# A change to a kernel

A Trainium2 kernel in Tile. Each change is traced through the code before it is run; then its result is given, and at the end why.

## The inputs

From the reference program:

~~~python
D_MODEL = 1024
BATCH = 1
SEQ = 512
DEPTH = 1
CTX_LEN = 256
GRID_W = 64
MIX_WIDTH = D_MODEL
FOURIER_WIDTH = MIX_WIDTH // 2
LRU_WIDTH = MIX_WIDTH // 2
FOURIER_HEADS = 8
FOURIER_HEAD_DIM = FOURIER_WIDTH // FOURIER_HEADS
LRU_HEADS = 8
LRU_HEAD_DIM = LRU_WIDTH // LRU_HEADS
IN_WIDTH = FOURIER_WIDTH + 2 * LRU_WIDTH
CONV_W = 4
LRU_C = 8.0
PEER_HEADS = 8
PEER_NKEYS = 128
PEER_EXPERTS = PEER_NKEYS * PEER_NKEYS
PEER_KEY_HALF = 128
PEER_TOPK = 16
PEER_CHUNK = 128
N_MOD = 6
EPS = 1e-6
kernel_name = 'hybrid_fnet_rglru_peer_block'
_drawn_inputs = setup_inputs
def setup_inputs(seed: int = 0) -> dict:
    key = jax.random.key(seed)
    ks = jax.random.split(key, 24)
    D = D_MODEL
    def nrm(k, shape, scale):
        return jax.random.normal(k, shape, jnp.float32) * scale
    u = jax.random.uniform(ks[14], (DEPTH, 2, LRU_WIDTH), jnp.float32, minval=0.9, maxval=0.999)
    a0 = u ** (1.0 / LRU_C)
    return {
        'x': nrm(ks[0], (BATCH, SEQ, D), 1.0),
        'c': nrm(ks[1], (BATCH, D), 1.0),
        'ctx': nrm(ks[2], (BATCH, CTX_LEN, D), 1.0),
        'c_ctx': nrm(ks[3], (D,), 1.0),
        'w_mod': nrm(ks[4], (DEPTH, D, N_MOD * D), 0.5 * D ** -0.5),
        'b_mod': nrm(ks[5], (DEPTH, N_MOD * D), 0.02),
        'norm1_g': 1.0 + nrm(ks[6], (DEPTH, D), 0.02),
        'w_in': nrm(ks[7], (DEPTH, D, IN_WIDTH), D ** -0.5),
        'conv_w': nrm(ks[8], (DEPTH, CONV_W, LRU_WIDTH), CONV_W ** -0.5),
        'conv_b': nrm(ks[9], (DEPTH, LRU_WIDTH), 0.02),
        'lru_w_a': nrm(ks[10], (DEPTH, 2, LRU_HEADS, LRU_HEAD_DIM, LRU_HEAD_DIM), LRU_HEAD_DIM ** -0.5),
        'lru_b_a': nrm(ks[11], (DEPTH, 2, LRU_WIDTH), 0.02),
        'lru_w_x': nrm(ks[12], (DEPTH, 2, LRU_HEADS, LRU_HEAD_DIM, LRU_HEAD_DIM), LRU_HEAD_DIM ** -0.5),
        'lru_b_x': nrm(ks[13], (DEPTH, 2, LRU_WIDTH), 0.02),
        'lru_lambda': jnp.log(a0) - jnp.log1p(-a0),
        'fourier_out_g': 1.0 + nrm(ks[15], (DEPTH, FOURIER_WIDTH), 0.02),
        'lru_out_g': 1.0 + nrm(ks[16], (DEPTH, LRU_WIDTH), 0.02),
        'w_out': nrm(ks[17], (DEPTH, MIX_WIDTH, D), MIX_WIDTH ** -0.5),
        'norm2_g': 1.0 + nrm(ks[18], (DEPTH, D), 0.02),
        'peer_w_q': nrm(ks[19], (DEPTH, D, PEER_HEADS * 2 * PEER_KEY_HALF), D ** -0.5),
        'peer_sub_keys': nrm(ks[20], (DEPTH, PEER_HEADS, 2, PEER_NKEYS, PEER_KEY_HALF), PEER_KEY_HALF ** -0.5),
        'peer_u': nrm(ks[21], (DEPTH, PEER_EXPERTS, D), D ** -0.5),
        'peer_v': nrm(ks[22], (DEPTH, PEER_EXPERTS, D), PEER_HEADS ** -0.5),
        'final_norm_g': 1.0 + nrm(ks[23], (D,), 0.02),
    }
def setup_inputs(seed=0):
    import zlib
    import numpy as np
    out = dict(_drawn_inputs(seed))
    spreads = {}
    factors = {'ctx': 3.404,
     'norm1_g': 7.05,
     'conv_b': 7.899,
     'lru_b_a': 27.992,
     'lru_b_x': 24.215,
     'fourier_out_g': 22.073,
     'lru_out_g': 53.708,
     'norm2_g': 28.134,
     'final_norm_g': 25.378}
    for name, (base, spread) in spreads.items():
        noise = np.random.default_rng([zlib.crc32(name.encode()), seed]).standard_normal(out[name].shape)
        drawn = base * np.exp(spread * noise) if base else spread * noise
        out[name] = __import__('jax').numpy.asarray(drawn.astype(out[name].dtype))
    for name, factor in factors.items():
        out[name] = (out[name] * factor).astype(out[name].dtype)
    return out
~~~

## The kernel

This version passes the check below. Parts that the changes do not touch are left out, as marked.

~~~python
import itertools
from contextlib import ExitStack
import numpy as np
import concourse.bass as bass
import concourse.tile as tile
from concourse import mybir
F32 = mybir.dt.float32
F32R = mybir.dt.float32r
F16 = mybir.dt.float16
U32 = mybir.dt.uint32
I32 = mybir.dt.int32
AF = mybir.ActivationFunctionType
ALU = mybir.AluOpType
P = 128
T = 512
C = 256
L = C + T
ND = 8
NB = 4
EPS = 1e-6
GSC = 8192.0
ROWLEN = [16, 8, 5, 4, 3, 2, 2, 2] + [1] * 8
START = [sum(ROWLEN[:r]) for r in range(16)]
NCAND = 50
TC = 16
TG = 128
TD = T - TG
NCH = TD // TC
# ... lines 29 to 42 stand in the diff
    V, S, G, PE = nc.vector, nc.scalar, nc.gpsimd, nc.tensor
    es = ExitStack()
    cpool = es.enter_context(tc.tile_pool(name="const", bufs=1))
    xpool = es.enter_context(tc.tile_pool(name="xres", bufs=1))
    raws = es.enter_context(tc.tile_pool(name="raw", bufs=2))
    wspl = es.enter_context(tc.tile_pool(name="wsplit", bufs=2))
    psum = es.enter_context(tc.tile_pool(name="psum", bufs=1, space=bass.MemoryType.PSUM))
    dpool = es.enter_context(tc.tile_pool(name="dram", bufs=1, space=bass.MemoryType.DRAM))
    def act(o, i, f, bias=None, scale=None, **kw):
        if bias is not None:
            kw["bias"] = bias
        if scale is not None:
            kw["scale"] = scale
        return S.activation(o, i, f, **kw)
    def after(ins, prev, why):
        if prev is not None:
            tc.add_manual_dep(ins, prev.name,
# ... lines 60 to 64 left out
    def in_order(first, engines):
        ins = traced()
        k = next(n for n in reversed(range(len(ins))) if ins[n] is first)
        prev = {}
        for i in list(ins[k:]):
# ... lines 70 to 72 left out
        return ins[-1], prev
    def hold_back(mark, engines):
        at, prev = mark
        ins = traced()
        k = next(n for n in reversed(range(len(ins))) if ins[n] is at)
        for i in list(ins[k + 1:]):
            if i.engine in engines and i.engine in prev:
                after(i, prev[i.engine], "program order")
    def tact(*a, **kw):
        ins = act(*a, **kw).ins
        after(ins, last[0], "activation table order")
        last[0] = ins
    def pst(tag="ps", n=512, dt=F32):
        return psum.tile([P, n], dt, tag=tag, name="ps_" + tag, bufs={"ps": 5, "pm": 1, "pa": 2}[tag])
    def load(ap, st="", cuts=1):
        t = raws.tile([P, 2048], F32, tag="raw" + st, name="raw")
        n = 2048 // cuts
        for c in range(cuts):
            nc.sync.dma_start(t[:, c * n:(c + 1) * n], ap[:, c * n:(c + 1) * n])
        return t
    lo_ins = [None]
    lo_by = [G]
    def split(dst, src, lo_eng=None):
        act(dst[0], src, AF.Copy)
        lo_ins[0] = (lo_eng or V).tensor_tensor(dst[1], src, dst[0].bitcast(F32), op=ALU.subtract).ins
        return dst
    def split_w(raw, h, lo_eng=None, st=""):
        return split((wspl.tile([P, 1024], F32R, tag="whi" + st, name="whi"),
                      wspl.tile([P, 1024], F32R, tag="wlo" + st, name="wlo")),
                     raw[:, h * 1024:(h + 1) * 1024], lo_eng)
    def mm3(ps, a, b, start, stop):
        PE.matmul(ps, a[0], b[0], start=start, stop=False)
        PE.matmul(ps, a[0], b[1], start=False, stop=False)
        PE.matmul(ps, a[1], b[0], start=False, stop=stop)
    def cut(pair, sl):
        return pair[0][:, sl], pair[1][:, sl]
    vec = cpool.tile([P, NV], F32, name="vec")
    first_load = nc.sync.dma_start(vec, vecs).ins
    ones = cpool.tile([P, P], F32, name="ones")
    V.memset(ones, 1.0)
    epst = cpool.tile([P, 1], F32, name="epst")
    V.memset(epst, EPS)
    mods = cpool.tile([P, 48], F32, name="mods")
    modc = cpool.tile([P, 16], F32, name="modc")
    def rsqrt(r, m, ss, n):
        tact(r, ss, AF.Abs_reciprocal_sqrt, bias=epst, scale=1.0 / n)
        V.tensor_scalar(m, ss, 1.0 / n, EPS, op0=ALU.mult, op1=ALU.add)
        V.scalar_tensor_tensor(m, m, -0.5, r, op0=ALU.mult, op1=ALU.mult)
        V.tensor_tensor(m, m, r, op=ALU.mult)
        V.scalar_tensor_tensor(r, m, 1.5, r, op0=ALU.add, op1=ALU.mult)
    x2 = [xpool.tile([P, T], F32, name=f"x{d}") for d in range(ND)]
    rstd2 = xpool.tile([P, T], F32, name="rstd2")
    p1 = ExitStack()
    bp = p1.enter_context(tc.tile_pool(name="b", bufs=NBUF))
    p1c = p1.enter_context(tc.tile_pool(name="p1c", bufs=1))
    def bt(dt=F32, n=L):
        return bp.tile([P, n], dt, tag="b", name="b")
    def bt2(n):
# ... lines 131 to 170 stand in the diff
    start = traced()[-1]
    lam = vec[:, V_LAM:V_LAM + 8]
    sp, e_, s_, q_, z8, n8 = (cpool.tile([P, 8], F32, name=n) for n in ("sp", "e_", "s_", "q_", "z8", "n8"))
    tact(e_, lam, AF.Abs)
# ... lines 175 to 220 stand in the diff
        for d in ds:
            sq = bt()
            act(sq[:, :n], src[d], AF.Square)
            if n == T:
                if d % 2 == 0:
                    even = sq
# ... lines 227 to 284 stand in the diff
        V.tensor_tensor(s_, s_, e_, op=ALU.mult)
        V.tensor_tensor(q_, s_, s_, op=ALU.mult)
        V.memset(sp, 1.0 / 17)
        yield
        for n in (15, 13, 11, 9, 7, 5, 3, 1):
            V.tensor_tensor(sp, sp, q_, op=ALU.mult)
            V.tensor_scalar(sp, sp, 1.0 / n, None, op0=ALU.add)
            if n in (11, 5):
                yield
        V.tensor_tensor(sp, sp, s_, op=ALU.mult)
        V.tensor_scalar(e_, lam, -1.0, 0.0, op0=ALU.mult, op1=ALU.max)
        V.scalar_tensor_tensor(sp, sp, 2.0, e_, op0=ALU.mult, op1=ALU.add)
# ... lines 297 to 307 stand in the diff
    for n in range(2):
        pad = p1c.tile([P, 259 + 8 * 67], F32, name=f"pad{n}")
        G.memset(pad, 0.0)
        pads.append(pad)
    def u_evac(k, psc, psx):
        pad = pads[k % 2]
        act(pad[:, 2:258], psc[:, :C], AF.Copy)
        act(pad[:, 259:].rearrange("p (r w) -> p r w", r=8)[:, :, 2:66],
            psx.rearrange("p (r w) -> p r w", r=8), AF.Copy)
    def conv(k):
        pad = pads[k % 2]
        pc = pad[:, :259]
        px = pad[:, 259:].rearrange("p (r w) -> p r w", r=8)
        y = bt()
        yc = y[:, :C]
        yx = y[:, C:].rearrange("p (r w) -> p r w", r=8)
        for j in range(4):
            cw = vec[:, V_CW + 4 * j + k:V_CW + 4 * j + k + 1]
            cb = vec[:, V_CB + k:V_CB + k + 1]
            if j == 0:
                V.tensor_scalar(yc, pc[:, 0:C], cw, cb, op0=ALU.mult, op1=ALU.add)
                V.tensor_scalar(yx, px[:, :, 0:64], cw, cb, op0=ALU.mult, op1=ALU.add)
            else:
                V.scalar_tensor_tensor(yc, pc[:, j:j + C], cw, yc, op0=ALU.mult, op1=ALU.add)
                V.scalar_tensor_tensor(yx, px[:, :, j:j + 64], cw, yx, op0=ALU.mult, op1=ALU.add)
        if "y" in dbg:
            nc.sync.dma_start(dbg["y"][k], y)
        ys[k] = (y, bt2(L))
    def y_split(k):
        split(ys[k][1], ys[k][0])
# ... lines 338 to 341 left out
    def gates(k):
        w, h = k // 2, k % 2
        y, yp = ys[k]
        for dr in range(2):
            gt = []
            for g in range(2):
                o = ((dr * 2 + g) * 2 + h) * P
                a = cut(gp[w], slice(o, o + P))
                psc = pst()
                psx = pst()
                mm3(psc[:, :C], a, cut(yp, slice(0, C)), True, True)
                mm3(psx, a, cut(yp, slice(C, L)), True, True)
                r = bt()
                o = (V_BA if g == 0 else V_BX) + 4 * dr + k
                tact(r[:, :C], psc[:, :C], AF.Sigmoid, bias=vec[:, o:o + 1])
                tact(r[:, C:], psx, AF.Sigmoid, bias=vec[:, o:o + 1])
                gt.append(r)
            G.tensor_tensor(gt[1], gt[1], y, op=ALU.mult)
            rr[k, dr], xx[k, dr] = gt
    aa = {}
    def decays(ks):
        for k in ks:
            for dr in range(2):
                o = 4 * dr + k
                r = rr[k, dr]
                a = aa[k, dr] = bt()
                tact(a, r, AF.Exp, scale=n8[:, o:o + 1])
                tact(r, r, AF.Tanh, scale=z8[:, o:o + 1])
                a2 = bt()
                G.tensor_tensor(a2, a, a, op=ALU.mult)
                V.scalar_tensor_tensor(r, a2, 1.0, r, op0=ALU.add, op1=ALU.mult)
    def scans(ks):
        for k in ks:
            for dr in range(2):
                r, xi, a = rr[k, dr], xx[k, dr], aa[k, dr]
                tact(r, r, AF.Sqrt)
                V.tensor_tensor(xi, xi, r, op=ALU.mult)
                if dr == 0:
                    V.tensor_tensor_scan(r, a, xi, 0.0, op0=ALU.mult, op1=ALU.add)
                    hsum.append(r)
                else:
                    V.tensor_tensor_scan(r[:, C - 1::-1], a[:, C - 1::-1], xi[:, C - 1::-1], 0.0,
                                         op0=ALU.mult, op1=ALU.add)
                    V.tensor_tensor_scan(r[:, L - 1:C - 1:-1], a[:, L - 1:C - 1:-1], xi[:, L - 1:C - 1:-1],
                                         r[:, 0:1], op0=ALU.mult, op1=ALU.add)
                    G.tensor_tensor(hsum[-1][:, C:], hsum[-1][:, C:], r[:, C:], op=ALU.add)
    c64_sb = p1c.tile([P, 2, 2, P], F32R, name="c64_sb")
    G.dma_start(c64_sb, c64)
    gel = []
    rawg = {}
    wpg = {}
    def gate_weights(k):
        w, h = k // 2, k % 2
        if h == 0:
            rawg[0] = load(wg[w], "U")
        wpg[k] = split_w(rawg[0], h, V, "U")
    def gate_branch(k):
# ... lines 399 to 405 stand in the diff
        pss = (pst(), pst())
        for d in range(ND):
            a = cut(wpu1[k % 2], slice(d * P, (d + 1) * P))
# ... lines 409 to 423 stand in the diff
    gp[0] = split_w(graw, 0)
    conv(0)
    y_split(0)
    u_block(2)
    gate_weights(0)
    conv(1)
    gates(0)
    y_split(1)
    conv(2)
    mod_cols(0)
    u_block(3)
    gate_weights(1)
    gates(1)
    y_split(2)
    conv(3)
    mod_cols(1)
# ... lines 440 to 445 left out
    gp[1] = split_w(graw, 1)
    scans([0, 1])
    mod_cols(2)
# ... lines 449 to 451 left out
    mod_cols(3)
    fps = [pst() for _ in range(4)]
    rawf = [load(wf[w]) for w in range(2)]
    def f_weights(k):
        return split_w(rawf[k // 2], k % 2)
    def f_mm(k, wp):
        for e in range(2):
            d = 2 * k + e
            b = cut(wp, slice(e * 512, (e + 1) * 512))
            for t4 in range(4):
                mm3(fps[t4], cut(hx[d], slice(C + t4 * P, C + (t4 + 1) * P)), b, d == 0, d == ND - 1)
    f0 = f_weights(0)
    f1 = f_weights(1)
    mod_cols(4, "U")
    mod_cols(5, "U")
# ... lines 467 to 471 left out
    f_mm(1, f1)
    mod_cols(6, "U")
    f1 = f_weights(3)
    scans([2])
    f_mm(2, f0)
    f_mm(3, f1)
    raw = load(dft, "U")
    dsb = [split_w(raw, s, V, "U") for s in range(2)]
    rawo = [load(wo[w]) for w in range(2)]
    def out_weights(k):
        wp = split_w(rawo[k // 2], k % 2, V, ("", "U")[k // 2 % 2])
        if k % 2 and k < 4:
            rawo.append(load(wo[2 + k // 2]))
        return wp
# ... lines 486 to 494 stand in the diff
            for t4 in range(4):
                a = cut(fs[t4], slice(k * P, (k + 1) * P))
                mm3(ps[:, s * 256:(s + 1) * 256], a, cut(dsb[s], slice(t4 * 256, (t4 + 1) * 256)), t4 == 0, t4 == 3)
        return split(bt2(512), ps)
    def dft_head(k, ab):
        pA = pst("pa")
        pB = pst("pa")
        mm3(pA[:, :258], (c64_sb[:, 0, 0], c64_sb[:, 0, 1]), cut(ab, slice(0, 258)), True, True)
        mm3(pB[:, :256], (c64_sb[:, 1, 0], c64_sb[:, 1, 1]), cut(ab, slice(256, 512)), True, True)
        bs = bt(F32, 256)
        act(bs, pB[:, :256], AF.Copy)
        Y = bt(F32, 512)
        act(Y[:, 0:257:256], pA[:, 0:257:256], AF.Copy)
        V.tensor_tensor(Y[:, 1:256], pA[:, 1:256], bs[:, 1:256], op=ALU.subtract)
        V.tensor_tensor(Y[:, 511:256:-1], pA[:, 1:256], bs[:, 1:256], op=ALU.add)
        if "fm" in dbg:
            nc.sync.dma_start(dbg["fm"][k], Y)
        return Y
    def scaled_split(src, col):
        hi, lo = bt2(512)
        act(hi, src, AF.Copy, scale=col)
        V.scalar_tensor_tensor(lo, src, col, hi.bitcast(F32), op0=ALU.mult, op1=ALU.subtract)
        return hi, lo
    def dft_out(k, Y):
        Ys.append(scaled_split(Y, vec[:, V_FG + k:V_FG + k + 1]))
    def dft_sum(k, Y):
        act(Y, Y, AF.Square)
        if k:
            G.tensor_tensor(Y0, Y0, Y, op=ALU.add)
    def rec_out(k):
        rx = hsum[k][:, C:]
        V.tensor_tensor(rx, rx, gel[k], op=ALU.mult)
        if "rx" in dbg:
            nc.sync.dma_start(dbg["rx"][k], rx)
        sq = sqr if k == 0 else bt(F32, 512)
        act(sq, rx, AF.Square)
        if k:
            G.tensor_tensor(sqr, sqr, sq, op=ALU.add)
    for k in range(NB):
        tact(gel[k], gel[k], AF.Gelu_apprx_tanh)
    ab0 = dft_seq(0)
    ab1 = dft_seq(1)
    sqr = bt(F32, 512)
# ... lines 538 to 553 stand in the diff
    dft_out(3, Y3)
    wpo[2] = out_weights(2)
    wpo[3] = out_weights(3)
    dft_sum(1, Y1)
    dft_sum(2, Y2)
    dft_sum(3, Y3)
    mr = []
    def rec_norm(k):
        rx = hsum[k][:, C:]
        G.tensor_tensor(rx, rx, r, op=ALU.mult)
        mr.append(scaled_split(rx, vec[:, V_LG + k:V_LG + k + 1]))
    def out_mm(k, wp, ms):
        pss = []
        for e in range(2):
            ps = pst("ps")
            for c in range(NB):
                o = (e * 4 + c) * P
                mm3(ps, cut(wp, slice(o, o + P)), ms[c], c == 0, c == NB - 1)
            pss.append(ps)
        return pss
    def out_add(k, pss, r=None):
        for e in range(2):
            d = 2 * (k % 4) + e
            if r is None:
                V.scalar_tensor_tensor(x2[d], pss[e], mods[:, 16 + d:17 + d], x2[d], op0=ALU.mult, op1=ALU.add)
            else:
                t = bt(F32, 512)
# ... lines 581 to 603 stand in the diff
            rsqrt(rF, bt(F32, 512), ssf, 512)
            r = bt(F32, 512)
            rsqrt(r, bt(F32, 512), ssr, 512)
        out_add(k, pss, rF if k < 4 else None)
        if k > 4:
            x2_sums(k - 5)
        if k + 4 < 8:
            wpo[k + 4] = out_weights(k + 4)
        if 0 < k < 3:
            rec_norm(2 * k - 2)
            rec_norm(2 * k - 1)
# ... lines 615 to 622 stand in the diff
            nc.sync.dma_start(dbg["x2"][d], x2[d])
    hold_back(opened, (S.engine, V.engine, PE.engine))
    p1.close()
    if "stop1" in dbg:
        for d in range(ND):
            nc.sync.dma_start(out[d], x2[d])
        es.close()
        return
    hp = es.enter_context(tc.tile_pool(name="h2", bufs=1))
    ap_ = es.enter_context(tc.tile_pool(name="acts", bufs=3))
    pt0 = ExitStack()
    tp = pt0.enter_context(tc.tile_pool(name="tmp", bufs=4))
    A2 = hp.tile([P, ND], F32, name="A2")
    V.tensor_scalar(A2, mods[:, 32:40], 1.0, None, op0=ALU.add)
    V.tensor_tensor(A2, A2, vec[:, V_N2:V_N2 + 8], op=ALU.mult)
    eyeR = hp.tile([P, P], F32R, name="eyeR")
    G.dma_start(eyeR, eye)
    def tmp():
        return tp.tile([P, T], F32, tag="sq", name="sq")
    h2 = []
    for d in range(ND):
        xn = tmp()
        hi, lo = hp.tile([P, T], F32R, name=f"h2h{d}"), hp.tile([P, T], F32R, name=f"h2l{d}")
        shift = mods[:, 24 + d:25 + d]
        V.scalar_tensor_tensor(xn, x2[d], A2[:, d:d + 1], rstd2, op0=ALU.mult, op1=ALU.mult)
        act(hi, xn, AF.Identity, bias=shift)
        V.scalar_tensor_tensor(lo, xn, shift, hi.bitcast(F32), op0=ALU.add, op1=ALU.subtract)
        h2.append((hi, lo))
# ... lines 651 to 659 left out
    qp = pq.enter_context(tc.tile_pool(name="q", bufs=2))
    def transposed(n):
        return tpool.tile([P, T], F16, name=n)
    posT, i1T, i2T, ghT, glT = (transposed(n) for n in ("posT", "i1T", "i2T", "ghT", "glT"))
    M = qp.tile([P, 4, 2, 8, 16], F32, name="M", bufs=1)
    I = qp.tile([P, 4, 2, 8, 16], U32, name="I", bufs=1)
    SC = qp.tile([P, 4, 8, 16], F32, name="SC", bufs=1)
    PO = qp.tile([P, 4, 8, 16], U32, name="PO", bufs=1)
    def top16(src, n, vals, idx):
        V.max(vals[:, 0:8], src)
        V.max_index(idx[:, 0:8], vals[:, 0:8], src)
        rest = qp.tile([P, n], F32, tag=f"rest{n}", name="rest")
        V.match_replace(rest, vals[:, 0:8], src, -3.4e38)
        V.max(vals[:, 8:16], rest)
        V.max_index(idx[:, 8:16], vals[:, 8:16], rest)
    def scores(h, p, kp, qT):
        sc = qp.tile([P, T], F32, tag="sc", name="sc")
        for b in range(2):
            ps = pst().rearrange("p (t c) -> p t c", t=2)
            for t in range(2):
                a = cut(qT, slice((2 * b + t) * P, (2 * b + t + 1) * P))
                PE.matmul(ps[:, t], a[0], kp[:, p].rearrange("p c k -> p (c k)"), start=True, stop=False)
                PE.matmul(ps[:, t, :P], a[1], kp[:, p, 0], start=False, stop=True)
            sc2 = qp.tile([P, 2, 256], F32, tag="sc2", name="sc2")
            act(sc2, ps, AF.Copy)
            G.tensor_tensor(sc[:, b * 256:(b + 1) * 256].rearrange("p (t k) -> p t k", t=2),
                            sc2[:, :, :P], sc2[:, :, P:], op=ALU.add)
        for t4 in range(4):
            top16(sc[:, t4 * P:(t4 + 1) * P], P, M[:, t4, p, h], I[:, t4, p, h])
# ... lines 689 to 693 left out
        for a in range(8):
            n = ROWLEN[a]
            V.tensor_tensor(cand[:, :, START[a]:START[a] + n], s2[:, :, 0:n],
                            s1[:, :, a:a + 1].to_broadcast([P, 4, n]), op=ALU.add)
        V.tensor_tensor(cand[:, :, 42:50], s1[:, :, 8:16], s2[:, :, 0:1].to_broadcast([P, 4, 8]), op=ALU.add)
        for t4 in range(4):
            top16(cand[:, t4], NCAND, SC[:, t4, h], PO[:, t4, h])
    def turn(n):
        return ("", "U")[n % 2]
    def act_tile():
        return ap_.tile([P, JG // 2, TD], F32, tag="act", name="act")
    def steps_a(g, lo_eng, done):
        for w in range(JG // 2):
            raw = load(u[g * (JG // 2) + w], "U" if lo_eng else turn(w))
            for h in range(2):
                wp = split_w(raw, h, lo_by[0] if lo_eng else None, "U" if lo_eng else turn(h))
                ps = pst("pa")
                for d in range(ND):
                    mm3(ps[:, :TD], cut(wp, slice(d * P, (d + 1) * P)), cut(h2[d], slice(TG, T)),
# ... lines 713 to 722 left out
    spilled = itertools.chain.from_iterable(steps_a(g, G, spill) for g in range(NSP))
    late = None
    for h in range(8):
        raw = load(wq[h])
        kraw = qp.tile([P, 256], F32, tag="kraw", name="kraw")
        nc.sync.dma_start(kraw, keys[h])
        kp = qp.tile([P, 2, 2, P], F32R, tag="kp", name="kp")
        split((kp[:, :, 0], kp[:, :, 1]), kraw.rearrange("p (s k) -> p s k", s=2), G)
        for p in range(2):
            wp = split_w(raw, p, G)
            ps = pst()
            for d in range(ND):
                mm3(ps, cut(wp, slice(d * P, (d + 1) * P)), h2[d], d == 0, d == ND - 1)
            qT = split((qp.tile([P, T], F32R, tag="qhi", name="qhi"),
                        qp.tile([P, T], F32R, tag="qlo", name="qlo")), ps)
# ... lines 738 to 746 left out
    V.tensor_tensor(EX, SCv, SCv[:, :, 0:1].to_broadcast([P, 32, 16]), op=ALU.subtract)
    act(EX, EX, AF.Exp)
    V.tensor_reduce(Z, EX, axis=mybir.AxisListType.X, op=ALU.add)
# ... lines 750 to 755 left out
    V.tensor_tensor(GL, EXv, GH, op=ALU.subtract)
# ... lines 757 to 764 left out
    r1T = qp.tile([P, T], F16, name="r1T", bufs=1)
    r2T = qp.tile([P, T], F16, name="r2T", bufs=1)
    for dst, src in ((posT, lambda a: PH[:, a]), (r1T, lambda a: IH[:, a, 0]), (r2T, lambda a: IH[:, a, 1]),
                     (ghT, lambda a: GH[:, a]), (glT, lambda a: GL[:, a])):
        ps = pst()
        for a in range(4):
            PE.matmul(ps[:, a * P:(a + 1) * P], src(a), ident, start=True, stop=True)
        act(dst, ps, AF.Copy)
    def gather_idx(dst, rT, base, terms, cond, op):
        acc = pst("pm")
        n = len(terms)
        todo = []
        def add(k, t):
            PE.matmul(acc, ident, t, start=(k == 0), stop=(k == n - 1))
        for k, (c, thr) in enumerate(terms):
            if c is None:
                PE.matmul(acc, selt[:, base + k], rT, start=(k == 0), stop=(k == n - 1))
                continue
            ps = pst()
            PE.matmul(ps, selt[:, base + k], rT, start=True, stop=True)
            t = qp.tile([P, T], F16, tag="lk", name="lk", bufs=3)
            V.scalar_tensor_tensor(t, cond, float(thr), ps, op0=op, op1=ALU.mult)
            todo.append((k, t))
            if len(todo) > 2:
                add(*todo.pop(0))
            if k % 4 == 3:
                next(spilled)
        for z in todo:
            add(*z)
        act(dst, acc, AF.Copy)
    gather_idx(i1T, r1T, 0, [(None, 0)] + [(1, START[a]) for a in range(1, 16)], posT, ALU.is_ge)
    bT = qp.tile([P, T], F16, name="bT", bufs=1)
    V.tensor_scalar(bT, posT, 40.0, None, op0=ALU.subtract)
    V.scalar_tensor_tensor(bT, posT, 42.0, bT, op0=ALU.is_ge, op1=ALU.mult)
    V.tensor_tensor(bT, posT, bT, op=ALU.subtract)
# ... lines 800 to 802 left out
        V.tensor_tensor(bT, bT, m, op=ALU.subtract)
# ... lines 804 to 814 left out
    iof = raws.tile([P, P, 2], F32, tag="raw", name="iof")
    G.iota(iof, pattern=[[1, P], [0, 2]], base=0, channel_multiplier=0, allow_small_or_imprecise_dtypes=True)
# ... lines 817 to 821 left out
    for ch in range(NCH):
        sl = slice(TG + ch * TC, TG + (ch + 1) * TC)
# ... lines 824 to 829 left out
        V.tensor_tensor(X0, iob, row(i1T), op=ALU.is_equal)
        V.tensor_tensor(Y0, iob, row(i2T), op=ALU.is_equal)
        V.tensor_tensor(Y1, Y0, row(ghT), op=ALU.mult)
        V.tensor_tensor(Y2, Y0, row(glT), op=ALU.mult)
# ... lines 834 to 844 left out
    for _ in spilled:
        pass
    po.close()
    pt.close()
    wpool = es.enter_context(tc.tile_pool(name="wts", bufs=NW))
    gpool = es.enter_context(tc.tile_pool(name="gts", bufs=2))
    rp = es.enter_context(tc.tile_pool(name="rows", bufs=3))
    class Weights:
        def __init__(self, g, at=None):
# ... lines 854 to 869 left out
        def make(self):
            j = len(self.ws)
            if j < JG:
                if self.n == j:
                    self.mul()
                self.ws.append(split((wpool.tile([P, TD], F32R, tag="wh", name="wh"),
                                      wpool.tile([P, TD], F32R, tag="wl", name="wl")),
                                     self.at[j // 4][:, j % 4]))
    def phase_v(g, cur, nxt=None):
# ... lines 879 to 881 left out
        for w in range(4):
            raw = load(v[4 * g + w], turn(w))
            for h in range(2):
                d = 2 * w + h
                wp = split_w(raw, h, None, turn(h))
                ps = pst()
                for j in range(JG):
                    mm3(ps[:, :TD], cut(wp, slice(j * P, (j + 1) * P)), ws[j], j == 0, j == JG - 1)
                xd = x2[d][:, TG:]
                V.scalar_tensor_tensor(xd, ps[:, :TD], mods[:, 40 + d:41 + d], xd, op0=ALU.mult, op1=ALU.add)
                if g == order[-1]:
                    sq = sum_squares(oacc, d, slice(TG, T), TD)
# ... lines 894 to 897 left out
        return sq if g == order[-1] else None
# ... lines 899 to 901 left out
    for z in range(2):
        ps = pst()
        for k in range(4):
            d = 4 * z + k
            o = ps[:, k * P:(k + 1) * P]
            PE.matmul(o, h2[d][0][:, 0:P], eyeR, start=True, stop=False)
            PE.matmul(o, h2[d][1][:, 0:P], eyeR, start=False, stop=True)
        act(hrow[:, z * 512:(z + 1) * 512], ps, AF.Copy)
# ... lines 910 to 912 left out
    def fetch(tab, s):
        t = rp.tile([P, 1024], F32, tag="row", name="row")
        G.indirect_dma_start(out=t[:TG], out_offset=None, in_=tab,
                                   in_offset=bass.IndirectOffsetOnAxis(ap=eidx[:TG, s:s + 1], axis=0))
        return t[:TG]
    def row_u(s):
        t = fetch(urow, s)
        ins = V.scalar_tensor_tensor(t, t, 1.0, hrow[:TG], op0=ALU.mult, op1=ALU.mult,
                                     accum_out=dots[:TG, s:s + 1])
        after(ins.ins, pace[0], "rows spread over the groups")
# ... lines 923 to 927 left out
    def row_v(s):
        t = fetch(vrow, s)
        o = oacc[:TG]
        if s == 0:
            ins = V.tensor_scalar(o, t, gw[:TG, s:s + 1], None, op0=ALU.mult)
        else:
            ins = V.scalar_tensor_tensor(o, t, gw[:TG, s:s + 1], o, op0=ALU.mult, op1=ALU.add)
        after(ins.ins, pace[0], "rows spread over the groups")
# ... lines 936 to 943 left out
    def sum_squares(acc, d, sl, n):
        sq = tmp2()[:, :n] if d else acc[:, :n]
        act(sq, x2[d][:, sl], AF.Square)
        if 0 < d < ND - 1:
            G.tensor_tensor(acc[:, :n], acc[:, :n], sq, op=ALU.add)
        return sq
    def finish(acc, sq, sl, n):
        ss = pst("pa")
        PE.matmul(ss[:, :n], ones, acc[:, :n], start=True, stop=False)
        PE.matmul(ss[:, :n], ones, sq, start=False, stop=True)
        m = tmp2()
        r = tmp2()
        for d in (1, 3, 5):
            act(x2[d][:, sl], x2[d][:, sl], AF.Copy, scale=vec[:, V_FN + d:V_FN + d + 1])
        rsqrt(r[:, :n], m[:, :n], ss[:, :n], 1024)
        for d in range(ND):
            xd = x2[d][:, sl]
            if d in (1, 3, 5):
                G.tensor_tensor(xd, xd, r[:, :n], op=ALU.mult)
            else:
                V.scalar_tensor_tensor(xd, xd, vec[:, V_FN + d:V_FN + d + 1], r[:, :n], op0=ALU.mult, op1=ALU.mult)
            nc.sync.dma_start(out[d][:, sl], xd)
    def rows_done():
        oh = rp.tile([P, 1024], F32R, tag="row", name="row")
        ol = rp.tile([P, 1024], F32R, tag="row", name="row")
        split((oh, ol), oacc)
        for d in range(ND):
            ps = pst()
            PE.matmul(ps[:, :TG], oh[:, d * P:(d + 1) * P], eyeR[:, :TG], start=True, stop=False)
            PE.matmul(ps[:, :TG], ol[:, d * P:(d + 1) * P], eyeR[:, :TG], start=False, stop=True)
            xd = x2[d][:, :TG]
            V.scalar_tensor_tensor(xd, ps[:, :TG], mods[:, 40 + d:41 + d], xd, op0=ALU.mult, op1=ALU.add)
            sq = sum_squares(hrow, d, slice(0, TG), TG)
        finish(hrow, sq, slice(0, TG), TG)
# ... lines 978 to 981 left out
    for n in share:
        place.append(place[-1] + n)
# ... lines 984 to 993 left out
    def phase_a(g, cur=None):
        at = []
        for _ in steps_a(g, None, lambda g, z, t: at.append(t)):
# ... lines 997 to 1001 left out
    for g in order:
# ... lines 1003 to 1005 left out
            nxt = Weights((g + 1) % NG) if g != order[-1] else None
        sq = phase_v(g, cur, nxt)
        cur = nxt
    finish(oacc, sq, slice(TG, T), TD)
    es.close()
def r12(a):
    a = np.ascontiguousarray(a, dtype=np.float32)
    b = a.view(np.uint32).astype(np.uint64)
    b = (b + 0x7FF + ((b >> 12) & 1)) & 0xFFFFF000
    return b.astype(np.uint32).view(np.float32)
def hilo(c):
    hi = r12(c.astype(np.float32))
    return hi, r12((c - hi.astype(np.float64)).astype(np.float32))
def prep(i):
# ... lines 1020 to 1034 stand in the diff
    a["wu"] = st(w[:, 512:1024])
    a["wg"] = st(w[:, 1024:])
    gt = np.zeros((P, 2, 2, 2, 2, P), np.float32)
    for g, n in enumerate(("lru_w_a", "lru_w_x")):
        z = i[n][0].reshape(2, 2, 2, 2, 64, 64)
        for s in range(2):
            gt[64 * s:64 * s + 64, :, :, g, :, 64 * s:64 * s + 64] = z[:, :, :, s].transpose(3, 1, 0, 2, 4)
    a["wgate"] = gt.reshape(P, 2048)
    a["wo"] = (i["w_out"][0].reshape(2, 4, P, 2, 4, P).transpose(0, 3, 2, 4, 1, 5)
               .reshape(4, P, 2048))
    a["wq"] = i["peer_w_q"][0].reshape(ND, P, 8, 2, P).transpose(2, 1, 3, 0, 4).reshape(8, P, 2048)
    a["keys"] = i["peer_sub_keys"][0].transpose(0, 3, 1, 2).reshape(8, P, 256)
    a["u"] = i["peer_u"][0].reshape(P, 64, 2, ND, P).transpose(1, 4, 2, 3, 0).reshape(64, P, 2048)
    a["v"] = (i["peer_v"][0].reshape(P, NG, JG, 4, 2, P).transpose(1, 3, 0, 4, 2, 5)
              .reshape(NG * 4, P, 2048))
    a["urow"] = i["peer_u"][0]
    a["vrow"] = i["peer_v"][0]
    t = np.arange(T)[:, None]
    k = np.arange(256)[None]
    ang = 2 * np.pi * ((t * k) % T) / T
    z = np.stack([np.cos(ang), np.sin(ang)]).astype(np.float32)
    z[1, :, 0] = 1.0 - 2.0 * (np.arange(T) % 2)
    a["dft"] = z.reshape(2, 4, P, 256).transpose(2, 0, 1, 3).reshape(P, 2048)
    m = np.arange(64)
    ang = 2 * np.pi * ((m[:, None] * m[None]) % 64) / 64
    nrm = 1.0 / np.sqrt(512.0 * 64.0)
    bd = np.zeros((2, P, P))
    for s in range(2):
        bd[0, 64 * s:64 * s + 64, 64 * s:64 * s + 64] = np.cos(ang) * nrm
        bd[1, 64 * s:64 * s + 64, 64 * s:64 * s + 64] = np.sin(ang) * nrm
    a["c64"] = np.stack([np.stack(hilo(bd[0])), np.stack(hilo(bd[1]))]).transpose(2, 0, 1, 3)
    a["sel"] = consts_sel()
    a["eye"] = np.eye(P, dtype=np.float32)
    return {n: np.ascontiguousarray(z) for n, z in a.items()}
def consts_sel():
    s = np.zeros((16, P, P), np.float32)
    for a in range(16):
        for h in range(8):
# ... lines 1073 to 1079 stand in the diff
    import concourse.tile as _tile
    from concourse import mybir as _mybir
    from concourse.bass_utils import run_bass_kernel_spmd as _run
    arr = prep({k: np.asarray(z) for k, z in inputs.items()})
    nc = _bacc.Bacc("TRN2", target_bir_lowering=False, num_devices=1)
    args = [nc.dram_tensor(n, arr[n].shape, _mybir.dt.from_np(arr[n].dtype), kind="ExternalInput").ap()
            for n in NAMES]
    o = nc.dram_tensor("out", (ND, P, T), F32, kind="ExternalOutput").ap()
    with _tile.TileContext(nc) as tc:
        build(tc, *args, o)
    r = _run(nc, [arr], core_ids=[0])
    return np.ascontiguousarray(r.results[0]["out"].reshape(1024, T).T)[None]
~~~

## The check

Each version is built for the chip and then run in the instruction-level simulator with its race detector on. The run must end, and the outputs must be finite and agree with the reference within bounds. A version can fail by a data race, a semaphore race, a deadlock, NaN or inf, wrong values, a read of memory that it has not written, or a refusal by the build. The simulator fills memory that was never written with NaN and refuses most reads of bytes that still belong to an earlier tile. Tile gives a tile its slot at its first write; tiles of one tag take their slots in the order in which the code first writes them, while other ready work may be reordered; a deadlock over slots is found when the kernel is built. The race detector takes semaphore waits and drains, with what follows from them, as order. Queue order serves between TensorE's matmuls and transposes, except in the row-tile case below; on another engine it does not order a compute instruction's write after an earlier compute instruction's read, whatever the distance. It also counts as data races, when nothing orders them, two engines on one PSUM bank and 32-partition quadrant, reads included; two matmuls from different row tiles of one tiling mode into one bank and quadrant; and two Pool instructions in which different Q7 cores both read or both write the same 16 partitions, the cores being counted from each operand's start partition. A wait on an engine's compute instruction covers its earlier compute instructions. Most reads of SBUF or PSUM bytes last written under another tensor's name are refused, padding included.

## Change 1, to the kernel above

~~~diff
--- before.py
+++ after.py
@@ -29,14 +29,14 @@
 NSP = 5
 JG = 8
 NG = P // JG
-V_BMOD, V_N1, V_N2, V_FN, V_CW, V_CB, V_BA, V_BX, V_LAM, V_FG, V_LG = (
-    0, 48, 56, 64, 72, 88, 92, 100, 108, 116, 120)
-NV = 124
+V_BMOD, V_N1, V_N2, V_FN, V_CW, V_CB, V_BA, V_BX, V_LAM, V_FG, V_LG, V_SEL = (
+    0, 48, 56, 64, 72, 88, 92, 100, 108, 116, 120, 124)
+NV = 132
 NBUF = 35
 NACT = 20
 NW = 8
 RA, RV, RS = 15, 13, 11
-def build(tc, xT, ctxT, c2, c2t, vecs, wm, wsh_d, wu, wf, wg, wgate, wo, wq, keys, u, v, urow, vrow,
+def build(tc, xT, ctxT, c2t, vecs, wm, wu, wf, wg, wgate, wo, wq, keys, u, v, urow, vrow,
           dft, c64, sel, eye, out, dbg=None):
     nc = tc.nc
     dbg = dbg or {}
@@ -131,40 +131,22 @@
         return bt(F32R, n), bt(F32R, n)
     cc = cpool.tile([P, ND, 2], F32, name="cc")
     nc.sync.dma_start(cc, c2t)
-    sil = [p1c.tile([P, 1024], F32, name="sil"), p1c.tile([P, 1024], F32, tag="t4k", name="t4k")]
-    for z in range(2):
-        nc.sync.dma_start(sil[z], bass.AP(tensor=c2.tensor, offset=c2.offset + z * 1024, ap=[[0, P], [1, 1024]]))
-    i2 = cpool.tile([2, 2], F32, name="i2")
-    nc.sync.dma_start(i2, eye[0:2, 0:2])
+    gel2 = p1c.tile([P, 1024], F32, name="gel2")
+    cc32 = cpool.tile([P, ND, 32], F32, name="cc32")
+    V.memset(cc32, 0.0)
     xn = [bt() for d in range(ND)]
-    wsc = {}
-    def load_sc(w):
-        if w < 2:
-            t = load(wm[w], "U")
-            wsc[2 * w], wsc[2 * w + 1] = t[:, :1024], t[:, 1024:]
-        else:
-            for b, tag in enumerate(("whiU", "wloU")):
-                t = wsc[2 * w + b] = wspl.tile([P, 1024], F32, tag=tag, name=tag)
-                nc.sync.dma_start(t, wm[w, :, b * 1024:(b + 1) * 1024])
-    wsh = {}
-    def load_sh(n, ds):
-        for d in ds:
-            wsh[d, n] = bt(F32, 512)
-            nc.sync.dma_start(wsh[d, n], wsh_d[d, n])
-    load_sc(0)
-    load_sc(1)
-    for d in range(4):
+    rawm = {}
+    def mod_load(n, st=""):
+        rawm[n] = load(wm[n // 8, n % 8], st)
+    for d in range(ND):
         nc.sync.dma_start(x2[d], xT[d])
-    load_sc(2)
-    for d in range(4, ND):
-        nc.sync.dma_start(x2[d], xT[d])
-    load_sc(3)
-    load_sh(0, range(4))
+    for n in range(4):
+        mod_load(n, ("", "U")[n % 2])
     for d in range(ND):
         nc.sync.dma_start(xn[d][:, :C], ctxT[d])
-    load_sh(0, range(4, ND))
+    for n in range(4, 8):
+        mod_load(n, ("", "U")[n % 2])
     rawu = {0: load(wu[0], cuts=2)}
-    load_sh(1, range(ND))
     rawu[1] = load(wu[1], "U")
     graw = load(wgate)
     in_order(first_load, (nc.sync.engine,))
@@ -175,46 +157,28 @@
     tact(e_, e_, AF.Exp, scale=-1.0)
     sg = cpool.tile([P, ND, 2], F32, name="sg")
     tact(sg, cc, AF.Sigmoid)
-    V.tensor_tensor(cc, cc, sg, op=ALU.mult)
-    for z in range(2):
-        for q in range(2):
-            sg = bt(F32, 512)
-            o = sil[z][:, q * 512:(q + 1) * 512]
-            tact(sg, o, AF.Sigmoid)
-            V.tensor_tensor(o, o, sg, op=ALU.mult)
-    def mod_dot(dst, wt, z):
-        junk = p1c.tile([P, 1024], mybir.dt.bfloat16, tag="junk", name="junk")
-        return V.scalar_tensor_tensor(junk, wt, 1.0, sil[z], op0=ALU.mult, op1=ALU.mult, accum_out=dst).ins
-    def mod_bias(a, b):
-        V.tensor_tensor(mods[:, a:b], mods[:, a:b], vec[:, V_BMOD + a:V_BMOD + b], op=ALU.add)
-    def sc_dots(w):
-        for k in (2 * w, 2 * w + 1):
-            mod_dot(mods[:, 8 + k:9 + k], wsc[k], 0)
-            tag = ("whi", "wlo")[k % 2]
-            pr = wspl.tile([P, 1024], F32, tag=tag, name=tag)
-            G.tensor_tensor(pr, wsc[k], sil[1], op=ALU.mult)
-            prods.append((pr, modc[:, 8 + k:9 + k]))
-    prods = []
-    def sc_sums(n):
-        for _ in range(n):
-            pr, dst = prods.pop(0)
-            act(pr, pr, AF.Copy, accum_out=dst)
-    shp = [pst("pa"), pst("pa")]
-    shr = [bt(F32, 512), bt(F32, 512)]
-    shT = pst("pm", 16)
-    shv = shT.rearrange("p (d z) -> p z d", z=2)
+    V.tensor_tensor(cc32[:, :, 0:2], cc, sg, op=ALU.mult)
+    modp = {}
+    def mod_mm(n):
+        m, d = n // 8, n % 8
+        if d == 0:
+            modp[m] = pst("pm")
+        t = rawm.pop(n)
+        for j in range(4):
+            PE.matmul(modp[m][32 * j:32 * j + 32], cc32[:, d], t[:, j * 512:(j + 1) * 512],
+                      start=(d == 0), stop=(d == ND - 1))
+    def mod_out(m):
+        sb = bt(F32, 512)
+        act(sb, modp[m], AF.Copy)
+        pT = pst("pa", 32)
+        for b in range(4):
+            PE.matmul(pT[:, 8 * b:8 * b + 8], sb[:, b * P:(b + 1) * P], vec[:, V_SEL:V_SEL + 8], start=True, stop=True)
+        pv = pT.rearrange("p (b j z) -> p z j b", b=4, j=4)
+        for z, mm in enumerate((mods, modc)[:2 if m == 0 else 1]):
+            sl = slice(16 * m, 16 * m + 16)
+            V.tensor_tensor(mm[:, sl].rearrange("p (j b) -> p j b", j=4), pv[:, z],
+                            vec[:, V_BMOD + 16 * m:V_BMOD + 16 * m + 16].rearrange("p (j b) -> p j b", j=4), op=ALU.add)
     hx = []
-    def shift_mm(n, ds):
-        for d in ds:
-            PE.matmul(shp[n][:2], cc[:, d, :], wsh[d, n], start=(d == 0), stop=(d == ND - 1))
-        if d == ND - 1:
-            act(shr[n][:2], shp[n][:2], AF.Copy)
-    def shift_cols(n):
-        for d in range(4 * n, 4 * n + 4):
-            PE.matmul(shT[:, 2 * d:2 * d + 2], shr[n][:2, d % 4 * P:(d % 4 + 1) * P], i2, start=True, stop=True)
-        sl = slice(4 * n, 4 * n + 4)
-        for z, mm in enumerate((mods, modc)):
-            V.tensor_tensor(mm[:, sl], shv[:, z, sl], vec[:, V_BMOD + 4 * n:V_BMOD + 4 * n + 4], op=ALU.add)
     rstd = bt()
     m = bt()
     def mean_squares(src, n, ss, ds):
@@ -227,58 +191,44 @@
                     continue
                 V.tensor_tensor(sq[:, :n], sq[:, :n], even[:, :n], op=ALU.add)
             PE.matmul(ss[:, :n], ones, sq[:, :n], start=(d < 2 if n == T else d == 0), stop=(d == ND - 1))
-    def norm1(eng, d, src, sl):
-        eng.tensor_tensor(xn[d][:, sl], src, rstd[:, sl], op=ALU.mult)
     sx, sc = slice(C, L), slice(0, C)
     ssx, ssc = pst(), pst()[:, :C]
-    sc_dots(0)
-    sc_dots(1)
-    mean_squares(x2, T, ssx, range(4))
-    sc_sums(2)
-    sc_dots(2)
-    mean_squares(x2, T, ssx, range(4, ND))
-    sc_sums(2)
+    mean_squares(x2, T, ssx, range(ND))
     rsqrt(rstd[:, sx], m[:, sx], ssx, 1024)
-    shift_mm(0, range(4))
-    sc_sums(2)
-    sc_dots(3)
-    for d in range(4):
-        norm1(V, d, x2[d], sx)
-        norm1(G, 4 + d, x2[4 + d], sx)
+    for n in range(3):
+        mod_mm(n)
     mean_squares([xn[d][:, sc] for d in range(ND)], C, ssc, range(ND))
-    sc_sums(2)
     rsqrt(rstd[:, sc], m[:, sc], ssc, 1024)
-    shift_mm(0, range(4, ND))
+    for n in range(3, 8):
+        mod_mm(n)
+    mod_out(0)
     A1 = cpool.tile([P, 2, ND], F32, name="A1")
     for z, mm in enumerate((mods, modc)):
-        V.tensor_tensor(mm[:, 8:16], mm[:, 8:16], vec[:, V_BMOD + 8:V_BMOD + 16], op=ALU.add)
         V.scalar_tensor_tensor(A1[:, z], mm[:, 8:16], 1.0, vec[:, V_N1:V_N1 + 8], op0=ALU.add, op1=ALU.mult)
-    for d in range(4):
-        norm1(V, d, xn[d][:, sc], sc)
-        norm1(G, 4 + d, xn[4 + d][:, sc], sc)
-    shift_cols(0)
-    def make_hx(d):
-        act(xn[d][:, :C], xn[d][:, :C], AF.Identity, bias=modc[:, d:d + 1], scale=A1[:, 1, d:d + 1])
-        act(xn[d][:, C:], xn[d][:, C:], AF.Identity, bias=mods[:, d:d + 1], scale=A1[:, 0, d:d + 1])
-        hx.append(split(bt2(L), xn[d]))
-        if "hx" in dbg:
-            nc.sync.dma_start(dbg["hx"][d], xn[d])
+    def hx_norm(d):
+        hx.append(bt2(L))
+        for z, src, sl, mm in ((1, xn[d][:, sc], sc, modc), (0, x2[d], sx, mods)):
+            V.scalar_tensor_tensor(xn[d][:, sl], src, A1[:, z, d:d + 1], rstd[:, sl], op0=ALU.mult, op1=ALU.mult)
+            act(hx[d][0][:, sl], xn[d][:, sl], AF.Identity, bias=mm[:, d:d + 1])
+    def hx_low(d):
+        for sl, mm in ((sc, modc), (sx, mods)):
+            V.scalar_tensor_tensor(hx[d][1][:, sl], xn[d][:, sl], mm[:, d:d + 1], hx[d][0][:, sl].bitcast(F32),
+                                   op0=ALU.add, op1=ALU.subtract)
     pss0 = [(pst(), pst()) for h in range(2)]
     def u_mm(pss, wps, d):
         for h in range(2):
             a = cut(wps[h], slice(d * P, (d + 1) * P))
             mm3(pss[h][0][:, :C], a, cut(hx[d], slice(0, C)), d == 0, d == ND - 1)
             mm3(pss[h][1], a, cut(hx[d], slice(C, L)), d == 0, d == ND - 1)
+    hx_norm(0)
     wpu = [split_w(rawu[0], 0)]
-    make_hx(0)
-    wpu.append(split_w(rawu[0], 1, G))
-    for d in range(1, 4):
-        make_hx(d)
-    shift_mm(1, range(4))
+    hx_norm(1)
+    hx_low(0)
+    wpu.append(split_w(rawu[0], 1))
+    hx_norm(2)
+    hx_low(1)
     u_mm(pss0, wpu, 0)
-    shift_mm(1, range(4, ND))
     u_mm(pss0, wpu, 1)
-    shift_cols(1)
     def decay_rates():
         V.tensor_scalar(s_, e_, 2.0, None, op0=ALU.add)
         V.reciprocal(s_, s_)
@@ -297,11 +247,15 @@
         V.tensor_scalar(z8, sp, 8.0, None, op0=ALU.mult)
         V.tensor_scalar(n8, sp, -8.0, None, op0=ALU.mult)
     decay = decay_rates()
-    for d in range(4, ND):
-        make_hx(d)
+    for d in range(3, ND):
+        hx_norm(d)
+        hx_low(d - 1)
         next(decay, None)
-    for d in range(2, ND):
-        u_mm(pss0, wpu, d)
+        u_mm(pss0, wpu, d - 1)
+    hx_low(ND - 1)
+    u_mm(pss0, wpu, ND - 1)
+    for _ in decay:
+        pass
     wpu1 = [split_w(rawu[1], h, V, "U") for h in range(2)]
     opened = in_order(start, (PE.engine, S.engine, V.engine))
     pads = []
@@ -399,7 +353,7 @@
         ps = pst("pa")
         for d in range(ND):
             mm3(ps, cut(wpg[k], slice(d * P, (d + 1) * P)), cut(hx[d], slice(C, L)), d == 0, d == ND - 1)
-        t = sil[1][:, k * 512:(k + 1) * 512] if k < 2 else bt(F32, 512)
+        t = gel2[:, k * 512:(k + 1) * 512] if k < 2 else bt(F32, 512)
         act(t, ps, AF.Copy)
         gel.append(t)
     def u_block(k):
@@ -409,15 +363,12 @@
             mm3(pss[0][:, :C], a, cut(hx[d], slice(0, C)), d == 0, d == ND - 1)
             mm3(pss[1], a, cut(hx[d], slice(C, L)), d == 0, d == ND - 1)
         u_evac(k, *pss)
-    rawm = {}
-    def mod_col(k, st="U"):
-        w, b = k // 2, k % 2
-        if b == 0:
-            rawm[0] = load(wm[4 + w], st)
-        mod_dot(mods[:, 16 + k:17 + k], rawm[0][:, b * 1024:(b + 1) * 1024], 0)
     def mod_cols(w, st=""):
-        mod_col(2 * w, st)
-        mod_col(2 * w + 1, st)
+        mod_load(8 + w, st)
+        if w:
+            mod_mm(7 + w)
+        if w == 8:
+            mod_out(1)
     start = traced()[-1]
     u_evac(0, *pss0[0])
     u_evac(1, *pss0[1])
@@ -486,9 +437,7 @@
     fs = [split(bt2(512), fps[t4]) for t4 in range(4)]
     scans([3])
     wpo = {k: out_weights(k) for k in range(2)}
-    mod_bias(16, 24)
     Ys = []
-    ssf = pst("pm")
     def dft_seq(k):
         ps = pst()
         for s in range(2):
@@ -538,16 +487,14 @@
     for k in range(NB):
         rec_out(k)
     Y0 = dft_head(0, ab0)
-    mod_col(14)
+    mod_cols(7)
     ab0 = dft_seq(2)
-    mod_col(15)
     Y1 = dft_head(1, ab1)
     dft_out(0, Y0)
     ab1 = dft_seq(3)
-    mod_col(16)
     Y2 = dft_head(2, ab0)
     dft_out(1, Y1)
-    mod_col(17)
+    mod_cols(8)
     Y3 = dft_head(3, ab1)
     dft_out(2, Y2)
     dft_sum(0, Y0)
@@ -581,23 +528,25 @@
                 V.scalar_tensor_tensor(t, pss[e], mods[:, 16 + d:17 + d], r, op0=ALU.mult, op1=ALU.mult)
                 G.tensor_tensor(x2[d], x2[d], t, op=ALU.add)
     sq2 = bt(F32, 512)
-    ss2 = pst("pa")
+    ss2 = []
     def x2_sums(k):
+        if k == 3:
+            ss2.append(pst("pa"))
         for e in range(2):
             d = 2 * k + e
             sq = bt(F32, 512) if d else sq2
             act(sq, x2[d], AF.Square)
             if d == ND - 1:
-                PE.matmul(ss2, ones, sq, start=False, stop=True)
+                PE.matmul(ss2[0], ones, sq, start=False, stop=True)
             elif d == ND - 2:
-                PE.matmul(ss2, ones, sq2, start=True, stop=False)
-                PE.matmul(ss2, ones, sq, start=False, stop=False)
+                PE.matmul(ss2[0], ones, sq2, start=True, stop=False)
+                PE.matmul(ss2[0], ones, sq, start=False, stop=False)
             elif d:
                 G.tensor_tensor(sq2, sq2, sq, op=ALU.add)
     for k in range(8):
         pss = out_mm(k, wpo[k], Ys if k < 4 else mr)
         if k == 0:
-            ssr = pst("pa")
+            ssf, ssr = pst("pa"), pst("pa")
             PE.matmul(ssf, ones, Y0, start=True, stop=True)
             PE.matmul(ssr, ones, sqr, start=True, stop=True)
             rF = bt(F32, 512)
@@ -615,8 +564,9 @@
         if k < 7:
             mod_cols(9 + k, "U")
     x2_sums(3)
-    rsqrt(rstd2, bt(F32, 512), ss2, 1024)
-    mod_bias(24, 48)
+    rsqrt(rstd2, bt(F32, 512), ss2[0], 1024)
+    mod_mm(23)
+    mod_out(2)
     in_order(start, (PE.engine, S.engine, V.engine))
     if "x2" in dbg:
         for d in range(ND):
@@ -1020,15 +970,14 @@
     a = {}
     a["xT"] = i["x"][0].T.reshape(ND, P, T)
     a["ctxT"] = i["ctx"][0].T.reshape(ND, P, C)
-    a["c2"] = np.stack([i["c"][0], i["c_ctx"]])
     cols = lambda z: z.reshape(-1, P).T
     a["vecs"] = np.concatenate([cols(z) for z in (
         i["b_mod"][0], i["norm1_g"][0], i["norm2_g"][0], i["final_norm_g"], i["conv_w"][0],
         i["conv_b"][0], i["lru_b_a"][0], i["lru_b_x"][0], i["lru_lambda"][0],
-        i["fourier_out_g"][0], i["lru_out_g"][0])], 1)
-    a["c2t"] = a["c2"].reshape(2, ND, P).transpose(2, 1, 0)
-    a["wm"] = i["w_mod"][0][:, 1024:].reshape(1024, 20, 2, P).transpose(1, 3, 2, 0).reshape(20, P, 2048)
-    a["wsh"] = i["w_mod"][0][:, :1024].reshape(ND, P, 2, 512).transpose(0, 2, 1, 3)
+        i["fourier_out_g"][0], i["lru_out_g"][0])]
+                               + [np.eye(P, dtype=np.float32).reshape(P, 4, 32)[:, :, :2].reshape(P, 8)], 1)
+    a["c2t"] = np.stack([i["c"][0], i["c_ctx"]]).reshape(2, ND, P).transpose(2, 1, 0)
+    a["wm"] = i["w_mod"][0].reshape(ND, P, 3, 2048).transpose(2, 0, 1, 3)
     w = i["w_in"][0]
     st = lambda m: m.reshape(ND, P, 2, 2, P).transpose(2, 1, 3, 0, 4).reshape(2, P, 2048)
     a["wf"] = w[:, :512].reshape(2, 4, P, 512).transpose(0, 2, 1, 3).reshape(2, P, 2048)
@@ -1073,7 +1022,7 @@
             s[a, h * 16 + a, h * 16:h * 16 + 16] = 1
     z = np.concatenate([s[:1], s[1:] - s[:-1], s, np.eye(P, dtype=np.float32)[None]])
     return z.transpose(1, 0, 2).astype(np.float16)
-NAMES = ["xT", "ctxT", "c2", "c2t", "vecs", "wm", "wsh", "wu", "wf", "wg", "wgate", "wo", "wq", "keys",
+NAMES = ["xT", "ctxT", "c2t", "vecs", "wm", "wu", "wf", "wg", "wgate", "wo", "wq", "keys",
          "u", "v", "urow", "vrow", "dft", "c64", "sel", "eye"]
 def kernel(**inputs):
     import concourse.bacc as _bacc
~~~

### Trace

1. Hunks in order.
- Header: `V_SEL`=124, `NV`=132; `c2`, `wsh_d` dropped from `build`.
- Opening: `sil`, `i2`, `wsc`, `wsh` removed; `gel2` [P,1024] and `cc32` [P,8,32] added; `mod_load(n)` loads `wm[n//8, n%8]` into tag `raw` or `rawU`.
- Modulation: `mod_mm` writes tag `pm` at partitions 32j; `mod_out` uses one `bt` tile and a `pa` tile of 32 columns.
- Norm: `hx_norm` and `hx_low` replace `norm1` and `make_hx`; the `u_mm` calls are interleaved.
- `gate_branch`: `gel2` takes the place of `sil[1]`.
- `mod_cols(w, st="")`: loads 8+w, multiplies 7+w, and calls `mod_out(1)` at w==8.
- `ssf` moves from `pm` to `pa`; `mod_bias(16, 24)` goes.
- `mod_col(14..17)` become `mod_cols(7)` and `mod_cols(8)`.
- `ss2` is created late; `mod_mm(23)` and `mod_out(2)` end phase 1.
- `prep` and `NAMES` follow.

2. Do the vector columns add up? 48+8+8+8+16+4+8+8+8+4+4 = 124, plus 8 selector columns gives 132 = `NV`. `NAMES` matches the argument order of `build`. `eye` is still read by `eyeR`.

3. Is the index map of the modulation right? `wm` is `reshape(ND, P, 3, 2048).transpose(2, 0, 1, 3)`, so tile (m, d) is rows 128d.. and columns 2048m... `mod_mm` puts column 2048m+512j+x into row 32j+z. The selector has a 1 at r = 32j+z in column 2j+z. For each b, `pT[p, 8b+2j+z]` receives `sb[32j+z, 128b+p]`. The view `"p (b j z) -> p z j b"` sends that to `mods` column 16m+4j+b, which is chunk (2048m+512j+128b)/128. For m=2, j=3, b=3 that is column 47, the last one. The values agree.

4. Are the matmuls legal in one bank? The four outputs have M=32 at partitions 0, 32, 64 and 96, K=128 and 512 fp32 columns, one full bank. The Trainium skill's PSUM page says `first_mm` clears the bank only over the quadrants written, so `start=(d == 0)` for j=1 does not disturb j=0. These are column tiles of one row tile. All 32 rows of each quadrant are written, because `V.memset(cc32, 0.0)` fills the 30 spare columns before `cc32[:, :, 0:2]` is written. The copy of all 128 rows into `sb` therefore reads no unwritten byte. In `pT` every matmul starts afresh and covers separate columns.

5. `hx_norm` and `hx_low`: xn = src·A1·rstd, hi = rounded xn+shift, lo = (xn+shift)−hi. This is the former product and sum in another order. The context part reads `xn[d][:, :C]` in place. `hx_low(d-1)` is emitted before `u_mm(d-1)`, and `hx_low(7)` before `u_mm(7)`. `A1` follows `mod_out(0)`, which writes both `mods` and `modc` 0..15.

6. Does the opening load order close? Tag `raw` has two slots: n0, n2, n4, n6, `rawu[0]`, `graw`. Tag `rawU`: n1, n3, n5, n7, `rawu[1]`. Load 4 waits for `mod_mm(0)`, which of these loads needs only load 0. The context loads are issued on sync before load 4, so the `mod_mm(3)` that follows the context sums on TensorE is reachable. Load 7 waits for `mod_mm(3)`, and `graw` for `mod_mm(6)`. No cycle.

7. PSUM tags. `pm` (1): `modp[0]` ends at `mod_out(0)`, `modp[1]` spans n 8..15, `modp[2]` spans 16..23, and `ssf` no longer uses it. `pa` (2): `pT` falls between pairs of `dft_head`; `ssf` and `ssr` are both read at k==0 before `ss2` is first written. No cycle there.

8. Now the loads of `mod_cols`, each of which holds its slot until the next call. w=0: load 8 goes into `raw` beside `graw`. w=1: load 9 waits for `mod_mm(8)`, emitted just after it and independent of it. w=2: load 10, `mod_mm(9)`. w=3: load 11, `mod_mm(10)`. Then `rawf` needs two `raw` slots while load 11 holds one. `rawf[1]` waits for either `mod_mm(11)` or `f_weights(1)`; neither needs `rawf[1]`. w=4,5,6 use "U". The `dft` load takes a `rawU` slot beside load 14, after `mod_mm(13)`. All closed as far as printed; lines 440-445, 449-451 and 467-471 are left out, but w=0..6 are all visible.

9. `mod_cols(7)` and `mod_cols(8)` pass no `st`. The old `mod_col(14)` defaulted to `st="U"`; the new default is `st=""`, so loads 15 and 16 go to tag `raw`. Who holds `raw` then? `rawo = [load(wo[w]) for w in range(2)]` puts wo0 and wo1 into its two slots. `out_weights(0)` and `out_weights(1)` read wo0, and at k=1 `rawo.append(load(wo[2 + k // 2]))` loads wo2 into the slot wo0 left. wo1 is `rawo[1]`, read only by k=2 and k=3, that is by `wpo[2] = out_weights(2)` and `wpo[3] = out_weights(3)`. wo2 is read by k=4 and 5, later still. So load 15 has no slot until `out_weights(3)` has run, or later.

10. Can `out_weights(2)` and `(3)` run first? `mod_cols(8)` emits `mod_mm(15)`, which needs load 15, then `mod_out(1)`, whose `act(sb, modp[1], AF.Copy)` on ScalarE needs `mod_mm(15)`. After that come `dft_head(3, ab1)`, `dft_out(2)`, `dft_sum(0)`, `dft_out(3)` and only then the two splits, whose first instruction is also an `act` on ScalarE. The closing `in_order(start, (PE.engine, S.engine, V.engine))` covers everything from `u_evac(0, ...)` on. Its body is partly left out (lines 70-72), but `prev` per engine and the "program order" dependency in `hold_back` show a per-engine chain in traced order. So the splits cannot pass the `mod_out(1)` copy.

11. The cycle: load 15 → slot of wo1 → splits in `out_weights(2)`/`(3)` on ScalarE → the earlier copy in `mod_out(1)` → `mod_mm(15)` → load 15. Could load 15 overtake wo2 and take wo0's slot? Tiles of one tag are first written in code order, and wo2 is loaded in `out_weights(1)`, well before `mod_cols(7)`. Could the `raw` tag be deeper? `raws` is opened with `bufs=2`, and `load` gives no override. The cycle stays closed on every schedule.

12. Remaining places: `mod_cols(9..15, "U")` load 17..23 and multiply 16..22, then 23; the counts are right. Load 16 shares the `raw` trouble behind load 15. `gel2` has 1024 columns for k=0,1, which fits.

13. Weighing: arithmetic, legality and banks hold. The slot cycle on tag `raw` is certain given the per-engine chain and would be met while scheduling, before any simulation. The forecast is a deadlock found at build; the remaining doubt rests on the unseen part of `in_order`.

Verdict before the run: it deadlocks (chance of passing: 5 in 100).

### Result

The version deadlocked.

~~~text
DeadlockException: Deadlock detected!
Tile raw_1325 (needed by I-1326, InstDMACopy from kernel.py::91) is waiting for a slot of tag 'raw' (without tag= or offset=, a tile's tag is its name) of pool 'raw' (bufs=2); all of that tag's slots are held by raw_1198, raw_1232.
Tile raw_1638 (needed by I-1639, InstDMACopy from kernel.py::91) is waiting for a slot of tag 'rawU' of pool 'raw' (bufs=2); all of that tag's slots are held by raw_1533, raw_1586.
If the tiles on a line above must be live at the same time, raise bufs= for their tag or give some of them another tag.
  line 1037, in kernel: with _tile.TileContext(nc) as tc:
~~~

## Trying a fix

Steps 9 to 11 found this: `raw_1325` is load 15, held up by `raw_1198` (wo1) and `raw_1232` (wo2). On `rawU`, `raw_1638` is load 19, behind loads 17 and 18 (`raw_1533`, `raw_1586`), a consequence. Loads 15 and 16 must go to `rawU`.

~~~diff
--- before.py
+++ after.py
@@ -488,5 +488,5 @@
         rec_out(k)
     Y0 = dft_head(0, ab0)
-    mod_cols(7)
+    mod_cols(7, "U")
     ab0 = dft_seq(2)
     Y1 = dft_head(1, ab1)
@@ -495,5 +495,5 @@
     Y2 = dft_head(2, ab0)
     dft_out(1, Y1)
-    mod_cols(8)
+    mod_cols(8, "U")
     Y3 = dft_head(3, ab1)
     dft_out(2, Y2)
~~~

On `rawU`, load 15 takes the slot of the `dft` tile, free once the `dsb` splits are done; load 16 follows `mod_mm(14)`, load 17 `mod_mm(15)`, and so on to load 23, each after a multiply emitted earlier. Tag `raw` keeps only wo0 to wo3 there. No tile is added, so space is unchanged. The remaining doubt is a fault that the simulation, not reached so far, may show. Chance of passing: 85 in 100.

The patched version passed the check.

The run confirms that tag `raw` was the fault and that the `rawU` wait was its consequence: both are gone after two arguments changed, though the patched version was not run on a chip. The patch cures the fault for the check. It adds no dependency by hand and gives up no part of the change; loads 15 and 16 take the tag that the default of `mod_col` gave. That both loads must go to `rawU` said too much: the message also names a larger `bufs=`, and the run does not show that load 16 had to move with load 15. No other printed call needs mending.

## Why change 1 failed

The rule is in the message and the check: a tile waits for a slot of its tag, here with `bufs=2`, and tiles of one tag are first written in code order. The lines were protected before by the default `st="U"` of `mod_col`, which kept `mod_col(14)` and `mod_col(16)` off tag `raw` while `rawo` filled it.

On a chip. The build stops while the instructions are being ordered, so no program exists and nothing reaches a chip.

The trace in hindsight. The forecast was right. Step 9 decided it, by setting the lost `"U"` default against who holds `raw`; steps 10 and 11 closed the cycle. Step 10 rested on the left-out body of `in_order` (lines 70-72), inferred from `hold_back`; the result agrees with that inference. Step 8 rested partly on left-out lines too. The trace did not predict the `rawU` line of the message, but it follows from the same stalled matmul.

To carry over. When a change moves a tile to another tag, as a helper's new default does at each call that omits the argument, list the tiles that hold that tag's slots there. Check that the last readers of at least one of them can run without waiting, through order on an engine, data or another slot, for an instruction that needs the new tile.
